# A change to a kernel

A Trainium2 kernel in raw Bass. Each change is traced through the code before it is run; then its result is given, and at the end why.

## The inputs

From the reference program:

~~~python
D_MODEL = 1024
BATCH = 1
SEQ = 256
DEPTH = 1
GRID_W = 64
CTX_LEN = 256
MLA_HEADS = 8
MLA_Q_RANK = 256
MLA_KV_RANK = 256
MLA_NOPE = 64
MLA_ROPE = 32
MLA_V = 64
MLA_SCALE = (MLA_NOPE + MLA_ROPE) ** -0.5
Q_BLOCK = 128
RET_HEADS = 4
RET_DK = 128
RET_DV = 128
RET_CHUNK = 128
D_FF = 2816
CONV_WIDTH = 3
ROPE_BASE = 10000.0
EPS = 1e-6
MLA_WIDTH = MLA_HEADS * MLA_V
RET_WIDTH = RET_HEADS * RET_DV
MIX_WIDTH = MLA_WIDTH + RET_WIDTH
IN_SIZES = (MLA_Q_RANK, MLA_KV_RANK, MLA_ROPE, RET_HEADS * RET_DK, RET_HEADS * RET_DK, RET_WIDTH, RET_WIDTH)
IN_SPLITS = tuple(int(v) for v in np.cumsum(IN_SIZES)[:-1])
IN_COLS = int(sum(IN_SIZES))
CHUNK = 64
D_MIX = D_MODEL
SWA_HEAD_DIM = 64
SWA_HEADS = (D_MIX // 2) // SWA_HEAD_DIM
SWA_KV_HEADS = 2
SWA_WIDTH = SWA_HEADS * SWA_HEAD_DIM
SWA_KV_WIDTH = SWA_KV_HEADS * SWA_HEAD_DIM
WINDOW = 128
WINDOW_CHUNKS = WINDOW // CHUNK
HGRN_HEAD_DIM = 128
HGRN_WIDTH = D_MIX - SWA_WIDTH
D_IN = sum(IN_SIZES_2)
MEM_LEN = 256
def setup_inputs(seed=0):
    out = dict(first_inputs(seed))
    for name, value in second_inputs(seed + 1).items():
        if name != "x":
            out[name + "_2"] = value
    return out
def setup_inputs(seed=0):
    import zlib
    import numpy as np
    out = dict(_drawn_inputs(seed))
    spreads = {}
    factors = {'g_norm1': 7.161,
     'g_q': 8.0,
     'g_kv': 8.0,
     'g_ret': 8.0,
     'g_norm2': 6.408,
     'conv_b': 6.005,
     'sinks_2': 64.0,
     'hgrn_lb_2': 5.966}
    for name, (base, spread) in spreads.items():
        noise = np.random.default_rng([zlib.crc32(name.encode()), seed]).standard_normal(out[name].shape)
        drawn = base * np.exp(spread * noise) if base else spread * noise
        out[name] = __import__('jax').numpy.asarray(drawn.astype(out[name].dtype))
    for name, factor in factors.items():
        out[name] = (out[name] * factor).astype(out[name].dtype)
    return out
~~~

## The kernel

This version passes the check below. Parts that the changes do not touch are left out, as marked.

~~~python
import math
from contextlib import ExitStack
import concourse.bass as bass
import numpy as np
from concourse import mybir
F32 = mybir.dt.float32
F32R = mybir.dt.float32r
U32 = mybir.dt.uint32
ALU = mybir.AluOpType
ACT = mybir.ActivationFunctionType
AX_X = mybir.AxisListType.X
P = 128
D = 1024
KD = D // P
T = 2
# ... lines 16 to 20 left out
MLA_H, NOPE, ROPE = 8, 64, 32
DQ = NOPE + ROPE
MLA_SCALE = DQ ** -0.5
# ... lines 24 to 33 left out
UNIT = 1024
NRAW = 6
NSPLIT = 3
C_ID = 0
# ... lines 38 to 49 left out
C_SWA = C_E1
# ... lines 51 to 53 left out
def constants():
# ... lines 55 to 81 left out
    for t in range(T):
# ... lines 83 to 85 left out
        at = C_SWA + t * P
# ... lines 87 to 168 left out
for _name, _, _n in NORMS:
# ... lines 170 to 175 left out
SLOT = {name: n for n, name in enumerate(SLOT_NAMES)}
POW_COLS = {**{f"{name}{t}": 1 for name in ("mixpost", "xpost", "ffnpost") for t in range(T)}, "ret": 8, "hgrn": 8, "final": 4}
ROUNDS = ([("mla", t, h) for t in range(T) for h in range(MLA_H)]
# ... lines 179 to 187 left out
GAIN_OF = {"mem": "g_mem_2", "cq": "g_q", "ckv": "g_kv", "ckvc": "g_kv", "mix": "g_mix_pre_2",
# ... lines 189 to 196 left out
PROBS = {"mla": 2, "swa": 4, "x": 4}
LATE_FIRST = {"wout0": (4, 6, 0, 2)}
PAIRS_FIRST = {"o": (2, 3, 0, 1)}
def copied_by_dve(kind, n):
    return kind != "mla" and n % 2 == 1
# ... lines 202 to 209 stand in the diff
    return (kind, t, h // per), h % per, h % per == per - 1
def build(nc, a, const, out):
    panels = plan_panels(a)
    units, units_of, summed = [], {name: [] for name, *_ in panels}, []
    def add_unit(name, k0, nk, cols, sources, kind):
        units_of[name].append(len(units))
        units.append((name, k0, nk, cols, sources))
        summed.append(kind == "sum")
    sums = [(name, k0, nk, cols, sources, kind) for p in SUMMED for name, kind, kt, nk, cols, sources in panels
            if name == f"ada{p}" for k0 in range(0, kt, nk)]
    for name, kind, kt, nk, cols, sources in panels:
        if kind == "sum":
            continue
        for other, n in EARLIER.get(name, ()):
            _, kind_, _, nk_, cols_, sources_ = next(x for x in panels if x[0] == other)
            add_unit(other, n * nk_, nk_, cols_, sources_, kind_)
        for n, k0 in enumerate(LATE_FIRST.get(name, range(0, kt, nk))):
            if any((name, n) in early for early in EARLIER.values()):
                continue
            add_unit(name, k0, nk, cols, sources, kind)
            for _ in range(SUMS_BESIDE.get((name, n), 0)):
                add_unit(*sums.pop(0))
    assert not sums
    last_unit = {name: us[-1] for name, us in units_of.items()}
# ... lines 234 to 239 stand in the diff
        n = sum(x < u for x in split_units) + NSPLIT - 1 - held
        return split_units[min(n, len(split_units) - 1)] + 1
    with ExitStack() as ctx:
        base = (nc.sbuf_base + 63) // 64 * 64
        at = [base]
        top = [0]
        def sb(name, shape, dt=F32):
            nbytes = (int(np.prod(shape[1:])) * 4 + 31) // 32 * 32
            t = nc.alloc_sbuf_tensor_at(name, shape, dt, offset=at[0])
            at[0] += nbytes
            top[0] = max(top[0], at[0])
            return t
        raw = [sb(f"raw{i}", [P, UNIT]) for i in range(NRAW)]
        w_hi = [sb(f"w_hi{i}", [P, UNIT], F32R) for i in range(NSPLIT)]
        w_lo = [sb(f"w_lo{i}", [P, UNIT], F32R) for i in range(NSPLIT)]
        res = sb("res", [P, T, D])
        row = sb("row", [P, T, D])
        h_at = at[0]
        hT_hi = sb("hT_hi", [P, KD, TOK], F32R)
        hT_lo = sb("hT_lo", [P, KD, TOK], F32R)
# ... lines 260 to 264 left out
        ident = k0[:, C_ID:C_ID + P]
# ... lines 266 to 289 left out
        at[0] = prob_at
        rstate = sb("rstate", [P, 2, 512])
        rtmp = sb("rtmp", [P, 2, 512])
        at[0] = epoch
# ... lines 294 to 296 left out
        at[0] = c_parts_at
# ... lines 298 to 314 left out
        at[0] = shared
# ... lines 316 to 321 left out
        at[0] = after_hc
# ... lines 323 to 328 left out
        at[0] = after_hc
# ... lines 330 to 333 left out
        at[0] = after_rows
# ... lines 335 to 339 left out
        at[0] = decay_at
        kT1 = sb("kT1", [P, MLA_H // 2, 2 * TOK])
        assert at[0] <= after_ret
        at[0] = after_ret
# ... lines 344 to 347 left out
        at[0] = h_at
# ... lines 349 to 351 left out
        at[0] = h_at
        kT0 = sb("kT0", [P, MLA_H // 2, 2 * TOK])
        kT = (kT0, kT1)
        at[0] = epoch + 4 * (C_END - C_E1 + 3 * D)
# ... lines 356 to 362 left out
        at[0] = epoch
# ... lines 364 to 372 left out
        qs_at = at[0]
# ... lines 374 to 385 left out
        end = at[0]
        at[0] = qs_at
        sxqT = sb("sxqT", [P, KD, TOK])
        at[0] = qs_at
        mix_row = sb("mix_row", [P, T, D])
# ... lines 391 to 397 stand in the diff
            return ctx.enter_context(nc.semaphore(name))
        raw_landed = [sem(f"raw_landed{i}") for i in range(NRAW)]
        w_hi_ready = sem("w_hi_ready")
        unit_ready = sem("unit_ready")
        w_used = sem("w_used")
# ... lines 403 to 431 left out
        ssq_ready = sem("ssq_ready")
        var_ready = sem("var_ready")
        rstd_ready = sem("rstd_ready")
# ... lines 435 to 440 stand in the diff
        decay_exp_ready = sem("decay_exp_ready")
        xi_ready = sem("xi_ready")
        qx_ready = sem("qx_ready")
# ... lines 444 to 449 left out
        res_ready = sem("res_ready")
# ... lines 451 to 466 left out
        def ready(eng, name):
            b, n = place[name]
            eng.wait_ge(filled[b], n + 1)
        def emptied(eng, name):
            b, n = place[name]
            eng.wait_ge(freed[b], n + 1)
        def ps(name):
            return bank[place[name][0]]
        def free(ins, name):
            ins.then_inc(freed[place[name][0]], 1)
        def vec(name, k=None):
            g, c, n = VEC[name]
            return vcol[g][:, c:c + n] if k is None else vcol[g][:, c + k:c + k + 1]
        def multiplied(eng, i):
            group, _, last = group_of(ROUNDS[i])
            if last:
                ready(eng, ("o",) + group)
            else:
                eng.wait_ge(pv_done, sum(not group_of(r)[2] for r in ROUNDS[:i + 1]))
# ... lines 486 to 495 left out
        def unit_view(t, u):
            _, _, nk, cols, _ = units[u]
            return t[:, 0:nk * cols]
# ... lines 499 to 503 left out
        def released(eng, u):
            if u in ends:
                ready(eng, ("end", units[u][0]))
            else:
                eng.wait_ge(w_used, inner[u])
# ... lines 509 to 558 left out
        RES = {"wout": 4, "down": 8, "final": 10, "mixpost": 14, "xpost": 18, "ffnpost": 22}
# ... lines 560 to 570 left out
        def _(pe):
            def claim(name, b):
                if uses[b]:
                    pe.wait_ge(freed[b], uses[b])
                place[name] = (b, uses[b])
                uses[b] += 1
                return bank[b]
            def fill(ins, name):
                ins.then_inc(filled[place[name][0]], 1)
            small = [0]
            def next_small():
                small[0] += 1
                return 4 + small[0] % 4
            side = [0]
            def next_side():
                side[0] ^= 1
                return 2 * side[0]
            def three(o, xh, xl, yh, yl, first, last, skip=False):
                pe.matmul(o, xh, yh, start=first, stop=False, skip_group_check=skip)
# ... lines 590 to 614 stand in the diff
                                               v == u and kk == nk - 1)
                                if v == u:
                                    fill(ins, use)
                                elif use == outs[-1]:
                                    ins.then_inc(w_used, 1)
                        yield
                        continue
                    first_k = units[u][1]
                    pe.wait_ge(unit_ready, u + 1)
                    hi, lo = halves_of_unit(u, nk)
                    final = u == last_unit[name]
                    begin = u == first_unit[name]
# ... lines 627 to 632 stand in the diff
                        if final:
                            fill(ins, use)
                    if not final:
                        ins.then_inc(w_used, 1)
                    yield
# ... lines 638 to 644 stand in the diff
                elif b is None:
                    b = next_side()
                for t in range(T):
                    outs.append((name, t))
                    claim(outs[-1], b + t)
                if ctxT is not None:
                    side[0] = 1
                    for t in range(T):
                        outs.append((name, T + t))
                        claim(outs[-1], b + 2 + t)
                def step(k, use, hi, lo, first, last):
                    t = use[1]
# ... lines 657 to 663 stand in the diff
                run(cols_steps(*args))
            def cols_steps(name, xh, xl, before=None):
                outs = [(name, 0), (name, 1)]
                b = next_side()
                for j in range(2):
                    claim(outs[j], b + j)
                def step(k, use, hi, lo, first, last):
                    for n in range(2):
                        c = (2 * use[1] + n) * P
                        o = ps(use)[:, n * TOK:(n + 1) * TOK]
                        f = first and n == 0
                        pe.matmul(o, hi[:, c:c + P], xh[:, k, :], start=f, stop=False, skip_group_check=True)
                        pe.matmul(o, hi[:, c:c + P], xl[:, k, :], start=False, stop=False, skip_group_check=True)
                        ins = pe.matmul(o, lo[:, c:c + P], xh[:, k, :], start=False, stop=last,
                                        skip_group_check=True)
                    return ins
                yield from panel(name, outs, step, before)
            def turn(name, wait_src=None, pairs=None, banks=None):
                src = turn_src(name)
                kt = next(x[1] for x in TURNS if x[0] == name)
                if name in UNSCALED:
                    pass
                elif wait_src is None:
                    rows_scaled(pe, name)
                else:
                    wait_src()
                if name in UNSCALED:
                    ps_ = list(pairs or range(kt // 2))
                    for p in ps_:
                        claim(("turn", name, p), banks[p % 2] if banks else next_small())
                    for t in range(T):
                        if t:
                            keep_busy(ps(("turn", name, ps_[0]))[:, P:2 * P], BUSY.get(name, 0))
                        for p in ps_:
                            pe.wait_ge(res_ready, RES[BEFORE[name]] - 2 * T + 2 * t + p // 2 + 1)
                            o = ps(("turn", name, p))
                            for kk in range(2):
                                c = (kk * T + t) * P
                                ins = pe.transpose(o[:, c:c + P], src(t, 2 * p + kk), ident)
                            if t == T - 1:
                                fill(ins, ("turn", name, p))
                    return
                for p in pairs or range(kt // 2):
                    use = ("turn", name, p)
                    o = claim(use, banks[p % 2] if banks else next_small())
                    for kk in range(2):
                        for t in range(T):
                            c = (kk * T + t) * P
                            ins = pe.transpose(o[:, c:c + P], src(t, 2 * p + kk), ident)
                    fill(ins, use)
            def turn_before(name):
                done = set()
                def before(k):
                    if k // 2 not in done:
                        done.add(k // 2)
                        turned(pe, name, k // 2)
                return before
# ... lines 721 to 735 left out
                def step(k, use, hi, lo, first, last):
                    pe.matmul(ps(use)[:, :], c_parts[:, k, :], hi, start=first, stop=False)
                    return pe.matmul(ps(use)[:, :], c_parts[:, k, :], lo, start=False, stop=last)
# ... lines 739 to 741 left out
            def sum_spread(p, b=None):
# ... lines 743 to 745 left out
                pe.wait_ge(unit_ready, last_unit[f"ada{p}"] + 1)
# ... lines 747 to 897 left out
            def attend(kind, work=(), between=None):
                rounds = [r for r in ROUNDS if r[0] == kind]
                start = ROUND[rounds[0]]
                def score(r):
                    i = ROUND[r]
                    _, t, h = r
# ... lines 904 to 936 left out
                def times_values(r):
                    i = ROUND[r]
                    _, t, h = r
# ... lines 940 to 945 left out
                    nk = key_tiles(kind, t)
# ... lines 947 to 980 left out
            def mixed(kind, sem_):
                for t in range(T):
                    emptied(pe, ("o", kind, t, 0))
                if sem_ is not None:
# ... lines 985 to 994 left out
            def ffn(up, down, pre, gen):
                run(cols_steps(f"{up}0", hT_hi, hT_lo, turn_before(pre)))
                for p in range(1, NFF):
                    cols_panel(f"{up}{p}", hT_hi, hT_lo)
                def before(k):
                    if k % 2 == 0:
                        pe.wait_ge(act_lo_ready, NFF * gen + k // 2 + 1)
                for p in range(2):
                    steps = rows_steps(f"{down}{p}", act_hi, act_lo, None if p else before)
                    for _ in range(8):
# ... lines 1005 to 1011 stand in the diff
                    for t in range(T):
                        emptied(pe, (f"gu{p}", t))
                    for kk in range(2):
                        for t in range(T):
# ... lines 1016 to 1024 stand in the diff
                        turn_product(p - 1)
                    run(steps)
                def before(k):
                    if k % 2 == 0:
                        emptied(pe, ("product", k // 2))
                steps = rows_steps("dn0", act_hi, act_lo, before)
                next(steps)
                next(steps)
                turn_product(NFF - 1)
                run(steps)
                rows_panel("dn1", act_hi, act_lo)
# ... lines 1036 to 1054 left out
            def step(k, use, hi, lo, first, last):
                c = slice(use[1] * P, (use[1] + 1) * P)
                o = ps(use)[:, 0:TOK]
                pe.matmul(o, hi[:, c], hT_hi[:, k, :], start=first, stop=False)
                pe.matmul(o, hi[:, c], hT_lo[:, k, :], start=False, stop=False)
                return pe.matmul(o, lo[:, c], hT_hi[:, k, :], start=False, stop=last)
# ... lines 1061 to 1181 left out
            def x_work():
                for n in range(6):
                    yield
                turn("xo", lambda: crossed(0), range(2), (0, 3))
                yield
                next(wo0)
# ... lines 1188 to 1194 stand in the diff
            next(wo1)
# ... lines 1196 to 1202 stand in the diff
            sp.dma_start(ident, const[:, C_ID:C_ID + P]).then_inc(in_ident, 16)
            for u, (name, k0, nk, cols, sources) in enumerate(units):
                slot = u % NRAW
                if u >= NRAW:
                    sp.wait_ge(unit_ready, u - NRAW + 1)
                dst = unit_view(raw[slot], u).rearrange("p (k n) -> p k n", k=nk)
                for c0, width, matrix, m0 in sources:
                    src = matrix[k0 * P:(k0 + nk) * P, m0:m0 + width].rearrange("(k p) n -> p k n", p=P)
                    sp.dma_start(dst[:, :, c0:c0 + width], src).then_inc(raw_landed[slot], 16)
# ... lines 1212 to 1219 left out
                for t in range(T):
                    if u == (2, 3)[t]:
                        sp.dma_start(res[:, t, :], a["x"][t * P:(t + 1) * P, :]).then_inc(in_x[t], 16)
                if u == first_unit["rq"]:
                    sp.dma_start(in_ctx[:, :, :], a["ctx"].rearrange("(t p) d -> p t d", p=P)).then_inc(in_ctxx, 16)
                if u == last_unit["qa"]:
                    sp.wait_ge(res_ready, RES["down"])
# ... lines 1227 to 1235 left out
            for p in range(2):
                sp.wait_ge(res_ready, RES["ffnpost"] - 2 * T + 3 * p + 1)
                sp.dma_start(out[0, P * p:P * p + P, 512 * p:512 * p + 512],
                             res[:, p, 512 * p:512 * p + 512]).then_inc(stored, 16)
            sp.wait_ge(stored, 16 * 2 * T)
        @block.gpsimd
        def _(pool):
# ... lines 1243 to 1251 left out
        def _(act):
            steps = [0]
            def step(ins):
                steps[0] += 1
                ins.then_inc(act_step, 1)
            def settle():
                act.wait_ge(act_step, steps[0])
            fed = [0]
            def feed(name, held=0):
                feed_units(reach(last_unit[name] + 1 if name else 0, held))
            def feed_units(stop):
                while fed[0] < min(stop, len(units)):
                    u = fed[0]
                    fed[0] += 1
                    if summed[u]:
# ... lines 1267 to 1275 stand in the diff
                while summed[n]:
                    n += 1
                feed_units(n + 1 if stop is None else min(n + 1, stop))
            for name, _ in VEC_GROUPS[0]:
# ... lines 1280 to 1291 left out
            def scale_row(name, src, dst):
                act.wait_ge(rstd_ready, POW[name] + 1)
                act.activation(dst, src, ACT.Copy, scale=rstd[:, SLOT[name], 1:2]).then_inc(row_ready_act, 1)
            def turn(name, after=None, pairs=None):
                kt = next(x[1] for x in TURNS if x[0] == name)
                hi, _, c = turn_dst(name)
                limit = reach(last_unit[after] + 1, 1) if after else 0
                if name in GAIN_OF:
                    emptied(act, ("vec", VEC[GAIN_OF[name]][0]))
                for p in pairs or range(kt // 2):
                    if p != 1:
                        feed_one(limit)
                    use = ("turn", name, p)
                    dst = hi[:, 2 * p:2 * p + 2, c:c + TOK]
                    if name in SHIFTED:
                        emptied(act, use)
                        act.activation(dst, fbuf[:, p % 2, :, :], ACT.Copy).then_inc(turn_hi, 1)
                        continue
                    ready(act, use)
                    if name in GAIN_OF:
                        act.activation(hi[:, 2 * p, c:c + TOK], ps(use)[:, 0:TOK], ACT.Copy,
                                       scale=vec(GAIN_OF[name], 2 * p))
                        act.activation(hi[:, 2 * p + 1, c:c + TOK], ps(use)[:, TOK:2 * TOK], ACT.Copy,
                                       scale=vec(GAIN_OF[name], 2 * p + 1)).then_inc(turn_hi, 1)
                    else:
                        act.activation(dst, ps(use)[:, :].rearrange("p (k t) -> p k t", k=2),
                                       ACT.Copy).then_inc(turn_hi, 1)
            def full(name, p):
# ... lines 1320 to 1322 left out
                before = turn_lo_at[name, p] - 2
                if before > 0:
                    act.wait_ge(turn_lo, before)
                for kk in range(2):
                    gain, shift = gain_shift(name, 2 * p + kk)
                    ins = act.activation(fbuf[:, p % 2, kk, :], ps(use)[:, kk * TOK:(kk + 1) * TOK], ACT.Identity,
                                         scale=gain, bias=shift)
# ... lines 1330 to 1334 left out
            act.activation(csilu[:, 0, :], vec("c"), ACT.Silu).then_inc(csilu_ready, 1)
            act.activation(csilu[:, 1, :], vec("c_ctx"), ACT.Silu).then_inc(csilu_ready, 1)
            act.wait_ge(csilu_ready, 2)
            for i in range(2):
                act.activation(c_parts[:, :, 64 * i:64 * i + 32],
                               csilu[:, i, :].unsqueeze(2).broadcast_to([P, KD, 32]), ACT.Copy).then_inc(c_hi_ready, 1)
# ... lines 1341 to 1413 left out
            for d in range(2):
                for h in range(RH):
                    act.activation(wctx[:, d, h, :], k1[:, C_WEXP - C_RCOS + 2 * d:C_WEXP - C_RCOS + 2 * d + 2],
                                   ACT.Exp, scale=lgam[:, 4 * d + h:4 * d + h + 1]).then_inc(wctx_ready, 1)
# ... lines 1418 to 1432 left out
            for h in range(RH):
                for d in range(2):
                    c = (C_XF, C_XB)[d] - C_RCOS
                    act.activation(xi[d][:, h, :], k1[:, c:c + TOK], ACT.Exp,
                                   scale=lgam[:, 4 * d + h:4 * d + h + 1]).then_inc(xi_ready, 1)
# ... lines 1438 to 1491 left out
            def attend(kind, events={}):
                scale = {"mla": MLA_SCALE, "swa": 1.0, "x": None}[kind]
# ... lines 1494 to 1496 left out
                def exponentials(r):
                    i = ROUND[r]
                    _, t, h = r
# ... lines 1500 to 1502 left out
                    before = i - PROBS[kind]
# ... lines 1504 to 1507 left out
                    ins = act.activation(prob_of(i)[:, 0:n], src, ACT.Exp, bias=nmax[:, i, 1:2],
                                         scale=xscale[:, 0, t:t + 1] if kind == "x" else scale,
# ... lines 1510 to 1539 left out
            def square_gated(panel_name, name, extra=False):
                for p in range(2):
# ... lines 1542 to 1547 left out
                    for t in range(T):
# ... lines 1549 to 1551 left out
                        act.wait_ge(res_ready, RES[panel_name] - 2 * T + T * p + t + 1)
# ... lines 1553 to 1564 left out
            for p in range(NFF):
# ... lines 1566 to 1568 left out
                for s in range(2):
# ... lines 1570 to 1573 left out
                    for j in range(2):
                        ch = KF * s + 2 * p + j
                        act.activation(conv[:, p % 2, s, j, :], ps(use)[:, j * TOK:(j + 1) * TOK], ACT.Identity,
                                       scale=vec("conv_w1", ch), bias=vec("conv_b", ch)).then_inc(conv_ready, 1)
# ... lines 1578 to 1583 left out
                act.activation(act_hi[:, 2 * p:2 * p + 2, :], prod[:, p % 2, :, :], ACT.Copy).then_inc(act_hi_ready, 1)
# ... lines 1585 to 1587 left out
            act.activation(mix_row[:, 1, :], row[:, 1, :], ACT.Copy, scale=rs12[:, 1:2]).then_inc(row_ready_act, 1)
            turn("mix", "wk1")
            act.wait_ge(res_ready, RES["down"])
# ... lines 1591 to 1626 left out
            act.activation(e_b[:, :, :], bmid[:, :, :], ACT.Exp, scale=-1.0).then_inc(hexp_ready, 1)
# ... lines 1628 to 1656 left out
            attend("swa", {1: [decay_last], 2: [decay_first], 3: [lambda: copy_row("ih", hi_row)],
                           6: [copy_kz], 7: [lambda: copy_row("gh", hg)], 13: [lambda: squares_of(0)],
                           15: [open_gate, lambda: squares_of(1), lambda: copy_row("wv0", Vx[:, :, 0:512])]})
            turn("o2", None, range(2))
# ... lines 1661 to 1670 stand in the diff
                for t in range(T):
                    act.wait_ge(res_ready, RES[after] - 2 * T + 2 * (t + 1))
                    square(name, 0, t, res[:, t, :])
            square_out("wout2_", "mixpost")
            feed_units(last_unit["wv1"] + 1)
# ... lines 1676 to 1686 left out
            act.wait_ge(xscale_ready, 2)
            attend("x", {3: [lambda: prepare("wo0", 1)], 4: [lambda: prepare("wo0", 2)],
                         7: [lambda: turn("xo", None, range(2))]})
# ... lines 1690 to 1697 stand in the diff
                ready(act, use)
                act.activation(act_hi[:, 2 * p:2 * p + 2, :], ps(use)[:, :].rearrange("p (k t) -> p k t", k=2),
                               ACT.Copy).then_inc(act_hi_ready, 1)
            act.wait_ge(rstd_ready, POW["ffnpre"] + 1)
            for p in range(NFF):
                feed_units(last_unit[f"gu{p}"] + 1)
# ... lines 1704 to 1706 left out
                for t in range(T):
# ... lines 1708 to 1710 left out
                    act.activation(sg[:, p % 2, t, :], ps((f"gu{p}", t))[:, 0:TOK], ACT.Silu,
                                   scale=rstd[:, SLOT["ffnpre"], t:t + 1]).then_inc(sg_ready, 1)
# ... lines 1713 to 1715 left out
            for p in range(2):
                act.wait_ge(res_ready, RES["ffnpost"] - 2 * T + p + 2)
                act.dma_start(out[0, P * p:P * p + P, 512 * (1 - p):512 * (1 - p) + 512],
                              res[:, p, 512 * (1 - p):512 * (1 - p) + 512]).then_inc(stored, 16)
        @block.vector
        def _(dve):
            steps = [0]
            def step(ins):
                steps[0] += 1
                ins.then_inc(dve_step, 1)
            def settle():
                dve.wait_ge(dve_step, steps[0])
# ... lines 1728 to 1730 left out
            def accumulate(u, ks=None):
                name, k0, nk, cols, _ = units[u]
                chunk = int(name[3:])
                acc = sum_of(chunk)
                dve.wait_ge(raw_landed[u % NRAW], landed[u])
                for k in ks or range(k0, k0 + nk):
# ... lines 1737 to 1751 left out
                    else:
                        ins.then_inc(unit_ready, 1)
            def feed_units(stop):
                while fed[0] < min(stop, len(units)):
                    u = fed[0]
                    fed[0] += 1
                    if summed[u]:
                        if units[u][1]:
                            dve.wait_ge(unit_ready, u)
                        k0, nk = units[u][1:3]
                        accumulate(u, range(k0 + 1, k0 + nk) if units[u - 1][0].startswith("down") else None)
                        continue
                    if units[u][0].startswith("down") and u + 1 < len(units) and summed[u + 1]:
                        if units[u + 1][1]:
                            dve.wait_ge(unit_ready, u)
# ... lines 1767 to 1774 stand in the diff
                dve.wait_ge(ssq_ready, c + T * parts)
                if parts == 1:
                    dve.tensor_scalar(var[:, n, 0:T], ssq[:, c:c + T], 1.0 / w, EPS, ALU.mult,
# ... lines 1778 to 1796 left out
            def turn(name, after=None, pairs=None, events={}):
                kt = next(x[1] for x in TURNS if x[0] == name)
                hi, lo, c = turn_dst(name)
                scaled = name in SHIFTED
                limit = reach(last_unit[after] + 1, 1) if after else 0
                def full(p):
                    use = ("turn", name, p)
                    ready(dve, use)
                    before = turn_lo_at[name, p] - 2 if p >= 2 else turn_lo_at[name, 0] - 1
                    if before:
                        dve.wait_ge(turn_lo, before)
# ... lines 1808 to 1814 left out
                def rest(p):
# ... lines 1816 to 1818 left out
                    if scaled:
                        dve.tensor_tensor(l, fbuf[:, p % 2, :, :], h.bitcast(F32), ALU.subtract).then_inc(turn_lo, 1)
# ... lines 1821 to 1844 left out
                free(dve.tensor_copy(vcol[g][:, :], ps(("vec", g))[:, 0:n]), ("vec", g))
# ... lines 1846 to 1848 left out
            for i in range(2):
                dve.tensor_tensor(c_parts[:, :, 64 * i + 32:64 * i + 64],
                                  csilu[:, i, :].unsqueeze(2).broadcast_to([P, KD, 32]),
                                  c_parts[:, :, 64 * i:64 * i + 32].bitcast(F32), ALU.subtract).then_inc(c_lo_ready, 1)
            feed(None)
            def spread(p):
# ... lines 1855 to 1931 left out
            for i in range(2):
                dve.tensor_tensor(lbc[:, 1 + i, :], lb[:, i * HH:(i + 1) * HH], lbc[:, 0, :],
                                  ALU.subtract).then_inc(lb_in_ready, 1)
# ... lines 1935 to 2077 left out
            def attend(kind, events={}, ahead={}):
# ... lines 2079 to 2081 left out
                def maxima(r):
                    i = ROUND[r]
                    _, t, h = r
# ... lines 2085 to 2132 left out
            def divide(r):
                kind, t, _ = r
                group, n, _ = group_of(r)
# ... lines 2136 to 2158 left out
            def gated(name, g):
                for p in range(2):
                    feed(f"{name}{p}", p)
                    for t in range(T):
# ... lines 2163 to 2173 left out
                        dve.tensor_tensor(res[:, t, c], res[:, t, c], o, ALU.add).then_inc(res_ready, 1)
                        if name == "down":
                            dve.wait_ge(res_ready, RES["down"] - 2 * T + T * p + t + 1)
                            dve.tensor_tensor(row[:, t, c], res[:, t, c], g_final[:, c], ALU.mult).then_inc(xg_ready, 1)
                            if p == 0:
                                feed_units(fed[0] + 1)
            def prenorm(name, after, ahead=None):
# ... lines 2181 to 2183 left out
                dve.wait_ge(res_ready, RES[after])
# ... lines 2185 to 2194 left out
            for p in range(NFF):
# ... lines 2196 to 2223 left out
                dve.tensor_tensor(act_lo[:, 2 * p:2 * p + 2, :], prod[:, p % 2, :, :],
                                  act_hi[:, 2 * p:2 * p + 2, :].bitcast(F32), ALU.subtract).then_inc(act_lo_ready, 1)
# ... lines 2226 to 2237 left out
            for t in range(T):
                dve.tensor_scalar(res[:, t, :], row[:, t, :], rstd[:, SLOT["final"], t:t + 1], None,
                                  ALU.mult).then_inc(res_ready, 1)
# ... lines 2241 to 2263 left out
            dve.tensor_tensor(by_chunk(bmid), by_chunk(cum), at_position(CH // 2 - 1), ALU.subtract).then_inc(cum_ready, 1)
            feed_units(first_unit["kva"] + 1)
            dve.tensor_tensor(by_chunk(logf), at_position(CH - 1), by_chunk(cum), ALU.subtract).then_inc(cum_ready, 1)
# ... lines 2267 to 2335 left out
            settle()
            for t in range(T):
                emptied(dve, ("ho", t))
# ... lines 2339 to 2344 stand in the diff
                    c = slice(512 * p, 512 * p + 512)
# ... lines 2346 to 2358 stand in the diff
                                             ALU.mult, ALU.add).then_inc(var_ready, 1)
                    times_gain(1, t)
                    dve.wait_ge(rstd_ready, n + 1)
                    for p in range(2):
                        half = slice(512 * p, 512 * p + 512)
# ... lines 2364 to 2369 stand in the diff
            turn("xpre", "wv1")
            feed("wv1")
            copy_row("wv1", Vx[:, :, 512:])
# ... lines 2373 to 2378 left out
            feed("wq1", 1)
            attend("x", {3: [lambda: prepare("wo0", 1)], 4: [lambda: prepare("wo0", 2)],
                         7: [lambda: turn("xo", None, range(2))]})
# ... lines 2382 to 2389 stand in the diff
                use = ("product", p)
                dve.wait_ge(act_hi_ready, NFF + p + 1)
                free(dve.tensor_tensor(act_lo[:, 2 * p:2 * p + 2, :],
                                       ps(use)[:, :].rearrange("p (k t) -> p k t", k=2),
                                       act_hi[:, 2 * p:2 * p + 2, :].bitcast(F32), ALU.subtract), use)
            for p in range(NFF):
                feed_units(last_unit[f"gu{p}"] + 1)
# ... lines 2397 to 2402 left out
                    free(dve.scalar_tensor_tensor(prod_row(p, t), ps(use)[:, TOK:], rstd[:, SLOT["ffnpre"], t:t + 1],
                                                  sg[:, p % 2, t, :], ALU.mult, ALU.mult), use)
# ... lines 2405 to 2425 left out
~~~

## The check

Each version is built for the chip and then run in the instruction-level simulator with its race detector on. The run must end, and the outputs must be finite and agree with the reference within bounds. A version can fail by a data race, a semaphore race, a deadlock, NaN or inf, wrong values, a read of memory that it has not written, or a refusal by the build. The simulator fills memory that was never written with NaN and refuses most reads of bytes that still belong to an earlier tile.

## Change 1, to the kernel above

~~~diff
--- before.py
+++ after.py
@@ -202,8 +202,11 @@
 SWA_DENSE = (0, 1, 2, 3, 4, 5, 6, 9, 11, 13, 15)
 def swa_units(n):
     return LEAD["swa"] + sum(r < n for r in SWA_DENSE)
-BUSY = {"start": 17, "spread": 8,  "ffnpre": 14, "gu0": 8}
-BY_ROW_TILE = ("wout2_1", "wo1", "dn1")
+BUSY = {"start": 17, "spread": 8, }
+BY_ROW_TILE = {"wout2_1": 2, "wo1": 3, "dn1": 2}
+HEAD = 3
+FRONT_HI = [(t, k) for t in range(T) for k in range(KD)]
+FRONT_LO = ([(0, k) for k in range(6)] + [(1, k) for k in range(6)] + [(0, 6), (0, 7), (1, 6), (1, 7)])
 def group_of(r):
     kind, t, h = r
     per = 2 if kind == "x" else 8
@@ -234,6 +237,11 @@
     first_unit = {name: us[0] for name, us in units_of.items()}
     split_units = [u for u in range(len(units)) if not summed[u]]
     split_of = {u: n for n, u in enumerate(split_units)}
+    apart = units_of["gu0"][:HEAD]
+    ring = [u for u in split_units if u not in apart]
+    slot_of = {u: n % NSPLIT for n, u in enumerate(ring)}
+    slot_of.update({u: NSPLIT + n for n, u in enumerate(apart)})
+    slot_before = {u: ring[n - NSPLIT] for n, u in enumerate(ring) if n >= NSPLIT}
     ends = set(last_unit.values())
     inner = np.cumsum([u not in ends and not summed[u] for u in range(len(units))]).tolist()
     def reach(u, held=0):
@@ -391,7 +399,12 @@
         at[0] = end
         Vx = sb("Vx", [P, T, D])
         assert at[0] >= ffn_end
+        kx_at = at[0]
         KxT = sb("KxT", [P, KD, TOK])
+        for where in (qs_at, end, kx_at):
+            at[0] = where
+            w_hi.append(sb(f"w_hi{len(w_hi)}", [P, UNIT], F32R))
+            w_lo.append(sb(f"w_lo{len(w_lo)}", [P, UNIT], F32R))
         assert top[0] <= nc.sbuf_usable_end, (top[0], nc.sbuf_usable_end)
         bank = [ctx.enter_context(nc.psum_tensor(f"bank{i}", [P, 512], F32)) for i in range(8)]
         def sem(name):
@@ -435,6 +448,8 @@
         row_ready = sem("row_ready")
         turn_hi = sem("turn_hi")
         turn_lo = sem("turn_lo")
+        front_hi = sem("front_hi")
+        front_lo = sem("front_lo")
         ret_row_ready = sem("ret_row_ready")
         wctx_ready = sem("wctx_ready")
         decay_ready = sem("decay_ready")
@@ -590,25 +605,52 @@
                 pe.matmul(o, xh, yl, start=False, stop=False, skip_group_check=skip)
                 return pe.matmul(o, xl, yh, start=False, stop=last, skip_group_check=skip)
             def halves_of_unit(u, nk):
-                slot = split_of[u] % NSPLIT
+                slot = slot_of[u]
                 return (unit_view(w_hi[slot], u).rearrange("p (k n) -> p k n", k=nk),
                         unit_view(w_lo[slot], u).rearrange("p (k n) -> p k n", k=nk))
             def keep_busy(o, n):
                 for _ in range(n):
                     pe.transpose(o, ident, ident)
-            def panel(name, outs, step, before=None):
+            def front_ready(t, k):
+                if k % 4 == 3:
+                    emptied(pe, ("front", t, k // 4))
+                else:
+                    n = FRONT_LO.index((t, k)) + 1
+                    pe.wait_ge(front_lo, sum(x % 4 != 3 for _, x in FRONT_LO[:n]))
+            def panel(name, outs, step, before=None, between=None):
                 _, kind, kt, nk, cols, _ = next(x for x in panels if x[0] == name)
                 place[("end", name)] = place[outs[-1]]
                 keep_busy(ps(outs[0])[:, 0:P], BUSY.get(name, 0))
-                tail = units_of[name][-2:] if name in BY_ROW_TILE else []
+                tail = units_of[name][-BY_ROW_TILE[name]:] if name in BY_ROW_TILE else []
+                head = units_of[name][:HEAD] if name == "gu0" else []
                 for u in units_of[name]:
-                    if tail and u == tail[0]:
+                    if u in head[:-1]:
                         continue
-                    if tail and u == tail[1]:
-                        for v in tail:
-                            pe.wait_ge(unit_ready, v + 1)
+                    if head and u == head[-1]:
+                        for use in outs:
+                            for v in head:
+                                if use == outs[0]:
+                                    pe.wait_ge(unit_ready, v + 1)
+                                hi, lo = halves_of_unit(v, nk)
+                                for kk in range(nk):
+                                    k = units[v][1] + kk
+                                    front_ready(use[1], k)
+                                    ins = step(k, use, hi[:, kk, :], lo[:, kk, :], k == 0, False)
+                                if use == outs[-1]:
+                                    ins.then_inc(w_used, 1)
+                                else:
+                                    between(v)
+                        yield
+                        continue
+                    if u in tail[:-1]:
+                        continue
+                    if tail and u == tail[-1]:
                         for use in outs:
                             for v in tail:
+                                if use == outs[0]:
+                                    pe.wait_ge(unit_ready, v + 1)
+                                elif v == u and between is not None:
+                                    between(v)
                                 hi, lo = halves_of_unit(v, nk)
                                 for kk in range(nk):
                                     ins = step(units[v][1] + kk, use, hi[:, kk, :], lo[:, kk, :], False,
@@ -627,6 +669,8 @@
                     for use in outs:
                         for kk in range(nk):
                             k = first_k + kk
+                            if name == "gu0":
+                                front_ready(use[1], k)
                             if before is not None:
                                 before(k)
                             ins = step(k, use, hi[:, kk, :], lo[:, kk, :], begin and kk == 0, final and kk == nk - 1)
@@ -638,7 +682,7 @@
             def run(steps):
                 for _ in steps:
                     pass
-            def rows_steps(name, xh, xl, before=None, ctxT=None, b=None):
+            def rows_steps(name, xh, xl, before=None, ctxT=None, b=None, between=None):
                 outs = []
                 if ctxT is not None:
                     b = 0 if b is None else b
@@ -657,7 +701,7 @@
                     sh, sl = (xh, xl) if t < T else ctxT
                     s = slice((t % T) * P, (t % T + 1) * P)
                     return three(ps(use)[:, 0:hi.shape[1]], sh[:, k, s], sl[:, k, s], hi, lo, first, last)
-                yield from panel(name, outs, step, before)
+                yield from panel(name, outs, step, before, between)
             def rows_panel(*args, **kwargs):
                 run(rows_steps(*args, **kwargs))
             def cols_panel(*args):
@@ -1005,7 +1049,15 @@
                         next(steps)
                     sum_spread(10 + p)
                     run(steps)
-            def gated_rows(pre):
+            def turn_front(t, half):
+                use = ("front", t, half)
+                o = claim(use, next_small())
+                pe.wait_ge(res_ready, RES["xpost"] - 2 * T + 2 * t + half + 1)
+                for j in range(4):
+                    k = 4 * half + j
+                    ins = pe.transpose(o[:, j * P:(j + 1) * P], res[:, t, k * P:(k + 1) * P], ident)
+                fill(ins, use)
+            def gated_rows():
                 def turn_product(p):
                     use = ("product", p)
                     o = claim(use, next_small())
@@ -1016,9 +1068,13 @@
                             c = (kk * T + t) * P
                             ins = pe.transpose(o[:, c:c + P], prod_row(p, t)[:, kk * P:(kk + 1) * P], ident)
                     fill(ins, use)
-                turn(pre)
+                turn_front(0, 1)
+                def second_tile(u):
+                    n = apart.index(u)
+                    if n:
+                        turn_front(1, n - 1)
                 for p in range(NFF):
-                    steps = rows_steps(f"gu{p}", hT_hi, hT_lo, None if p else turn_before(pre))
+                    steps = rows_steps(f"gu{p}", hT_hi, hT_lo, between=None if p else second_tile)
                     next(steps)
                     next(steps)
                     if p:
@@ -1188,7 +1244,7 @@
                 yield
             xo_before = turn_before("xo")
             wo0 = rows_steps("wo0", hT_hi, hT_lo, xo_before, b=2)
-            wo1 = rows_steps("wo1", hT_hi, hT_lo, xo_before, b=0)
+            wo1 = rows_steps("wo1", hT_hi, hT_lo, xo_before, b=0, between=lambda u: turn_front(0, 0))
             attend("x", x_work())
             next(wo0)
             turn("xo", lambda: crossed(1), range(2, 4), (4, 5))
@@ -1196,7 +1252,7 @@
             run(wo0)
             run(wo1)
             side[0] = 1
-            gated_rows("ffnpre")
+            gated_rows()
         @block.sync
         def _(sp):
             count = [0] * NRAW
@@ -1267,9 +1323,11 @@
                         continue
                     n = split_of[u]
                     act.wait_ge(raw_landed[u % NRAW], landed[u])
-                    if n >= NSPLIT:
-                        released(act, split_units[n - NSPLIT])
-                    act.activation(unit_view(w_hi[n % NSPLIT], u), unit_view(raw[u % NRAW], u),
+                    if u in apart:
+                        ready(act, ("o",) + group_of(ROUNDS[-1])[0])
+                    elif u in slot_before:
+                        released(act, slot_before[u])
+                    act.activation(unit_view(w_hi[slot_of[u]], u), unit_view(raw[u % NRAW], u),
                                    ACT.Copy).then_inc(w_hi_ready, 1)
             def feed_one(stop=None):
                 n = fed[0]
@@ -1661,10 +1719,19 @@
             act.wait_ge(hsq_ready, T * HH)
             prepare("wout2_0", 3)
             turn("o2", None, range(2, 4))
+            def front(t, ks):
+                for k in ks:
+                    ready(act, ("front", t, k // 4))
+                    act.activation(hT_hi[:, k, t * P:(t + 1) * P], ps(("front", t, k // 4))[:, k % 4 * P:(k % 4 + 1) * P],
+                                   ACT.Copy, scale=vec(GAIN_OF["ffnpre"], k)).then_inc(front_hi, 1)
             def square_out(panel_name, name):
                 for p in range(2):
                     feed(f"{panel_name}{p}", 2 * p)
+                    if name == "xpost":
+                        feed_units(apart[-1] + 1 if p else last_unit["wo1"] + 1)
                     for t in range(T):
+                        if name == "xpost" and p and t:
+                            front(0, range(4))
                         ready(act, (f"{panel_name}{p}", t))
                         square(name, p, t, ps((f"{panel_name}{p}", t))[:, :])
             def square_res(name, after):
@@ -1690,8 +1757,9 @@
             prepare("wo0", 3)
             turn("xo", None, range(2, 4))
             square_out("wo", "xpost")
-            turn("ffnpre")
-            feed_units(first_unit["gu0"] + NSPLIT)
+            front(0, range(4, KD))
+            front(1, range(KD))
+            feed_units(last_unit["gu0"] + 1)
             square_res("ffnpre", "xpost")
             def round_product(p):
                 use = ("product", p)
@@ -1767,8 +1835,8 @@
                         accumulate(u + 1, range(units[u + 1][1], units[u + 1][1] + 1))
                     n = split_of[u]
                     dve.wait_ge(w_hi_ready, n + 1)
-                    dve.tensor_tensor(unit_view(w_lo[n % NSPLIT], u), unit_view(raw[u % NRAW], u),
-                                      unit_view(w_hi[n % NSPLIT], u).bitcast(F32), ALU.subtract).then_inc(unit_ready, 1)
+                    dve.tensor_tensor(unit_view(w_lo[slot_of[u]], u), unit_view(raw[u % NRAW], u),
+                                      unit_view(w_hi[slot_of[u]], u).bitcast(F32), ALU.subtract).then_inc(unit_ready, 1)
             def variance(name):
                 c, w, parts = SUMS_BEFORE[name], WIDTH[name], PARTS[name]
                 n = SLOT[name]
@@ -2339,6 +2407,18 @@
                 dve.tensor_tensor(row[:, t, 512:], row[:, t, 512:], hg[:, t, :], ALU.mult).then_inc(hgrn_out_ready, 1)
             prepare("wout2_0", 3)
             turn("o2", None, range(2, 4))
+            def front(pieces):
+                for t, k in pieces:
+                    use = ("front", t, k // 4)
+                    dve.wait_ge(front_hi, FRONT_HI.index((t, k | 3)) + 1)
+                    h = slice(t * P, (t + 1) * P)
+                    ins = dve.scalar_tensor_tensor(hT_lo[:, k, h], ps(use)[:, k % 4 * P:(k % 4 + 1) * P],
+                                                   vec(GAIN_OF["ffnpre"], k), hT_hi[:, k, h].bitcast(F32),
+                                                   ALU.mult, ALU.subtract)
+                    if k % 4 == 3:
+                        free(ins, use)
+                    else:
+                        ins.then_inc(front_lo, 1)
             def postnorm(name, panel_name, n):
                 def times_gain(p, t, n=n):
                     use = (f"{panel_name}{p}", t)
@@ -2346,13 +2426,19 @@
                     dve.wait_ge(ssq_ready, SUMS_BEFORE[name] + T * p + t + 1)
                     free(dve.tensor_tensor(row[:, t, c], ps(use)[:, :], g_post[:, n, c], ALU.mult), use)
                 feed(f"{panel_name}0")
+                if name == "xpost":
+                    feed_units(last_unit["wo1"] + 1)
                 c = SUMS_BEFORE[name]
                 for t in range(T):
                     times_gain(0, t)
                 step(dve.tensor_scalar(sums[:, 0:T], ssq[:, c:c + T], 1.0 / D, EPS, ALU.mult, ALU.add))
                 feed(f"{panel_name}1", 2)
+                if name == "xpost":
+                    feed_units(apart[-1] + 1)
                 for t in range(T):
                     r, n = SLOT[f"{name}0"], POW[f"{name}{t}"]
+                    if name == "xpost" and t:
+                        front(FRONT_LO[:4])
                     dve.wait_ge(ssq_ready, c + T + t + 1)
                     settle()
                     dve.scalar_tensor_tensor(var[:, r, t:t + 1], ssq[:, c + T + t:c + T + t + 1], 1.0 / D, sums[:, t:t + 1],
@@ -2364,6 +2450,8 @@
                         emptied(dve, (f"{panel_name}{p}", t))
                         dve.scalar_tensor_tensor(res[:, t, half], row[:, t, half], rstd[:, r, t:t + 1],
                                                  res[:, t, half], ALU.mult, ALU.add).then_inc(res_ready, 1)
+                        if name == "xpost" and t and p == 0:
+                            front(FRONT_LO[4:6])
                         if name == "mixpost" and t == T - 1 and p == 0:
                             feed_units(last_unit["wv1"] + 1)
             postnorm("mixpost", "wout2_", 0)
@@ -2382,8 +2470,8 @@
             prepare("wo0", 3)
             turn("xo", None, range(2, 4))
             postnorm("xpost", "wo", 1)
-            turn("ffnpre")
-            feed_units(first_unit["gu0"] + NSPLIT)
+            front(FRONT_LO[6:])
+            feed_units(last_unit["gu0"] + 1)
             variance("ffnpre")
             dve.wait_ge(rstd_ready, POW["ffnpre"] + 1)
             def rest_of_product(p):
~~~

### Trace

1. Hunks, in order.
- Constants: two `BUSY` entries go; the `wo1` tail becomes 3 units; `HEAD`, `FRONT_HI`, `FRONT_LO` are new.
- `apart` is three `gu0` units on slots 3 to 5; `ring`, `slot_of`, `slot_before` cover the rest.
- `w_hi3..5` and `w_lo3..5` are placed at `qs_at`, `end`, `kx_at`.
- Semaphores `front_hi` and `front_lo` are added.
- PE `panel` gains `front_ready`, a head branch, per-unit tail waits and `between`; `rows_steps` passes `between` on.
- `turn_front` (banks 4 to 7, `res_ready`) replaces `turn(pre)`; `wo1` calls `turn_front(0, 0)`.
- ACT feeds by `slot_of`; ACT `front` writes `hT_hi`; the feeds move.
- DVE feeds by `slot_of`; DVE `front` writes `hT_lo`; its calls go into `postnorm`.

2. Space. Each new pair is 4096 + 4096 bytes. `sxqT`, `Vx` and `KxT` are 8192 bytes each, with `TOK` = 256 as the 512-column turn views imply. `top` does not grow.

3. Can the apart slots overwrite live attention operands? ACT runs `ready(act, ("o",) + group_of(ROUNDS[-1])[0])` before each such copy. The Trainium skill, "TensorE: Matmul & The Clock Gate", states that matmuls start and end in program order and that a transpose is a matmul. The last output fill therefore covers every PE read of the three tensors. DVE writes `w_lo` only after `w_hi_ready`. PE reads only after `unit_ready, v + 1`, so both halves are written under the new names first.

4. `assert at[0] >= ffn_end` suggests FFN buffers overlap `Vx`. Can they hit slot 4 while the head reads it? `sg` and `prod_row` come from the finished `gu0` banks, which are filled at unit 3, after all head matmuls. Their waits and the scratch target of `square` are in lines left out.

5. The ring. The `EARLIER` table is left out. PE consumes wo0 0, wo0 1, wo1 0, wo0 2, wo0 3, then the tail wo1 1, 2, 3.
- The tail fills exactly three slots. Their predecessors are wo1 0, wo0 2 and wo0 3 (an end), all finished before the tail.
- gu0 unit 3 follows wo1 1, gu1 0 follows wo1 2, gu1 1 follows the wo1 end, and gu1 2 follows the gu0 end.
- `w_used` rises for wo1 1 and wo1 2, then for gu0 0, 1 and 2 under `if use == outs[-1]`. This is the order that `inner` counts.
- The tail skips `before`, but `run(wo0)` has already waited on all four `xo` pairs.

6. `turn_front(0, 0)` sits inside the tile 1 pass of `wo1`, before the last unit. It waits `res_ready` ≥ 18 − 4 + 1 = 15, which is tile 0 half 0. Is there a cycle?
- `("wo1", 0)` was filled in the previous pass.
- Before squaring it, ACT feeds gu0 0 to 2. These need step 3's wait and raw slots freed six units back, at the latest wo0 3.
- DVE feeds the same units, then produces 15 and 16 with no front wait, because the guard is `name == "xpost" and t`.
The chain is acyclic.

7. Does the front overwrite `hT` under `wo1`? ACT writes `hT_hi[:, k, 0:128]` after the fill of `("front", 0, 0)`, which follows every tile 0 matmul. The remaining `wo1` matmuls read columns 128:256. The tile 1 fronts are transposed after `run(wo1)`. `hT_lo` writes wait on `front_hi` and inherit this order.

8. Banks. Four successive `next_small()` calls give four different banks, and each `claim` waits on `freed`. `wo1` and `gu0` use banks 0 and 1. The Trainium skill, "PSUM — Partial Sum Buffer", warns that ScalarE and VectorE collide even when both only read one bank. `dve.wait_ge(front_hi, FRONT_HI.index((t, k | 3)) + 1)` gives 4, 8, 12 and 16, so all four ACT reads of a bank end first. ACT increments in the order (0, 0..3), (0, 4..7), (1, 0..7), matching `FRONT_HI`. Each bank is freed by its last DVE reader, at `k % 4 == 3`.

9. Counting `front_lo` along the DVE order:
- (0,0..2) give 1 to 3, and (0,3) frees its bank.
- (0,4) and (0,5) give 4 and 5.
- (1,0..2) give 6 to 8, and (1,3) frees.
- (1,4) and (1,5) give 9 and 10.
- (0,6) gives 11, (0,7) frees, (1,6) gives 12, (1,7) frees.
`front_ready(1, 4)` has n = 11 with two freeing entries, so 9. `front_ready(0, 6)` has n = 13, so 11. Both agree with the list.

10. The head by hand.
- `turn_front(0, 1)` waits for 16, already produced.
- The claims of banks 0 and 1 wait for `times_gain(1, t)`. For t = 1 this needs ACT's last square, which precedes `front(0, range(4, KD))`.
- Tile 0: unit 0 takes k 0 and 1 with no turn. Unit 1 takes k 2 and 3, then `turn_front(1, 0)` waits for 17.
- Unit 2 takes k 4 and 5, which DVE makes right after 17. Then `turn_front(1, 1)` waits for 18, DVE's next instruction.
- Tile 1 takes k 0 to 5 once ACT runs `front(1, range(KD))`.
- Unit 3 is fed by both engines after their fronts and takes k 6 and 7 with `begin` false and `final` true.
Every wait has a producer that does not depend on a later PE instruction. `k == 0` starts each bank once. The generator yields twice, matching the two `next(steps)` calls.

11. Values. Column block j of a front bank holds `res[:, t, k*P:(k+1)*P]` transposed, with k = 4·half + j. It is read at `k % 4 * P` with gain k. hi = gain·x and lo = gain·x − hi, and all 16 pieces are written. The DVE instruction has one PSUM tensor input. `res` is next written in `ffnpost`, which depends on the FFN that follows the transposes.

12. Waits removed with `turn("ffnpre")`. The `res_ready` waits reappear in `turn_front`, and `turned` is replaced by `front_ready`. It was the last turn on all three engines, so no later wait needs its `turn_hi` or `turn_lo` counts. The `emptied(act, ("vec", ...))` wait is not repeated. The `vcol` copies are printed near the start of DVE's stream, ahead of the `res_ready` increment that gates each front fill. Whether `GAIN_OF` holds `ffnpre` is in lines left out. On how many semaphores the builder grants, the Trainium skill gives only the hardware's 256.

13. Weighing. No printed line leads to a race, a cycle or a wrong index. The riskiest new access is the early write of `w_hi3..5` over `sxqT`, `Vx` and `KxT`, closed by `ready(act, ("o",) + group_of(ROUNDS[-1])[0])`. The remaining doubt lies in unprinted aliases of those bytes. The version is expected to pass.

Verdict before the run: it passes the check (chance of passing: 76 in 100).

### Result

The version passed the check. It also gave the right result on a Trainium2 chip.

## Why change 1 passed

A near version failed with a data race:

~~~text
PsumBankConflict: PSUM bank conflict (core 0): DVE READ(bank7) and the earlier Activation READ(bank7) both use PSUM bank 7, partitions 0-31, and nothing orders them: the earlier instruction is Activation instruction #558 and engine DVE is only synchronized with Activation instructions through #555.
Prior Instruction I-7748 : ACT Activation wait:S[filled7]>=28 out=[dt.float32r@hT_hi_63_set+768:[[2048, 128], [1, 128]]] in=[dt.float32@bank7_set+384:[[512, 128], [1, 128]], 0, dt.float32@vcol1_71_set+43:[[108, 128], [1, 1]], 0] func=ActivationFunctionType.Copy  update:S[front_hi]++1
[cut]
~~~

From that version to this one:

~~~diff
--- before.py
+++ after.py
@@ -2411,5 +2411,5 @@
                 for t, k in pieces:
                     use = ("front", t, k // 4)
-                    dve.wait_ge(front_hi, FRONT_HI.index((t, k)) + 1)
+                    dve.wait_ge(front_hi, FRONT_HI.index((t, k | 3)) + 1)
                     h = slice(t * P, (t + 1) * P)
                     ins = dve.scalar_tensor_tensor(hT_lo[:, k, h], ps(use)[:, k % 4 * P:(k % 4 + 1) * P],
@@ -2445,6 +2445,4 @@
                                              ALU.mult, ALU.add).then_inc(var_ready, 1)
                     times_gain(1, t)
-                    if name == "xpost" and t:
-                        front(FRONT_LO[4:6])
                     dve.wait_ge(rstd_ready, n + 1)
                     for p in range(2):
@@ -2453,4 +2451,6 @@
                         dve.scalar_tensor_tensor(res[:, t, half], row[:, t, half], rstd[:, r, t:t + 1],
                                                  res[:, t, half], ALU.mult, ALU.add).then_inc(res_ready, 1)
+                        if name == "xpost" and t and p == 0:
+                            front(FRONT_LO[4:6])
                         if name == "mixpost" and t == T - 1 and p == 0:
                             feed_units(last_unit["wv1"] + 1)
~~~

The easiest place to break was the front banks, which both ScalarE and VectorE read. ACT's `front` reads one bank four times, one 128-column block per `k`, raising `front_hi` each time. DVE's `front` reads the same bank. The Trainium skill, "PSUM — Partial Sum Buffer", states that two engines on one bank and quadrant collide even when both only read, and even at disjoint columns. The message applies the same rule.

The near version waited with `FRONT_HI.index((t, k)) + 1`. For the first piece, (0, 0), that is `front_hi` ≥ 1, which orders DVE only after ACT's first read. The message shows that gap: DVE is synchronized through Activation #555, and the unordered read is #558, three later. I-7748 reads `bank7_set+384`, the fourth block, writes `hT_hi_63_set+768`, which is k = 3 of tile 0 with 256 columns per k, and raises `front_hi`. The DVE instruction is not printed; it is likely the `scalar_tensor_tensor` for (0, 0).

This version waits with `FRONT_HI.index((t, k | 3)) + 1`, giving 4, 8, 12 and 16. Every DVE read of a front bank follows all four ACT reads of it. The last DVE read, at `k % 4 == 3`, frees the bank. The other two hunks only move `front(FRONT_LO[4:6])`, which reads the next front bank, so they do not touch the reported pair.

The trace in hindsight. Step 8 decided it: it cited the read-against-read bank rule and got the waits 4, 8, 12 and 16. Step 1 slips in one detail that no later step uses: DVE's last call, `front(FRONT_LO[6:])`, stands after `postnorm("xpost", "wo", 1)`, not in `postnorm`. Step 5 rested on a guess, since the unit order of `wo0` and `wo1` depends on the unprinted `EARLIER` table. Step 2 inferred `TOK` = 256, and the offset 768 in the message agrees. Steps 4 and 12 rested on left-out lines. The run settles that `GAIN_OF` holds `ffnpre`, that two more semaphores are granted, and that the detector found no race on unprinted aliases of slots 3 to 5.

To carry over. When a change makes ScalarE and VectorE read one PSUM bank piece by piece, check that the second engine's first read waits for the first engine's last read of that bank. A wait for the matching piece alone covers the data but not the bank.
